# A change to a kernel

A Trainium2 kernel in Tile. Each change is traced through the code before it is run; then its result is given, and at the end why.

## The inputs

From the reference program:

~~~python
D_MODEL = 1024
BATCH = 1
SEQ = 256
DEPTH = 2
D_CONV = D_MODEL // 2
D_POOL = D_MODEL // 2
CONV_K = 31
POOL_WINDOWS = (2, 4, 8, 16)
N_POOL_GROUPS = len(POOL_WINDOWS)
POOL_GROUP = D_POOL // N_POOL_GROUPS
POOL_OUT_GROUP = D_MODEL // N_POOL_GROUPS
N_BRANCHES = 2
D_IN = 2 * D_CONV + D_POOL + N_BRANCHES * D_MODEL
N_EXPERT_GROUPS = 4
EXPERTS_PER_GROUP = 8
N_EXPERTS = N_EXPERT_GROUPS * EXPERTS_PER_GROUP
TOP_K = 2
D_EXPERT = D_MODEL // 4
N_MOD = 6
EPS = 1e-6
kernel_name = "hybrid_conformer_pool_hmoe_adaln"
_drawn_inputs = setup_inputs
def setup_inputs(seed: int = 0) -> dict:
    key = jax.random.key(seed)
    ks = jax.random.split(key, 24)
    f32 = jnp.float32
    nrm = lambda k, shape, scale: (jax.random.normal(k, shape, f32) * scale)
    return {
        "x": nrm(ks[0], (BATCH, SEQ, D_MODEL), 1.0),
        "c": nrm(ks[1], (BATCH, D_MODEL), 1.0),
        "mixer_norm_g": 1.0 + nrm(ks[2], (DEPTH, D_MODEL), 0.05),
        "w_ada": nrm(ks[3], (DEPTH, D_MODEL, N_MOD * D_MODEL), 0.5 * D_MODEL ** -0.5),
        "b_ada": nrm(ks[4], (DEPTH, N_MOD * D_MODEL), 0.02),
        "w_in": nrm(ks[5], (DEPTH, D_MODEL, D_IN), D_MODEL ** -0.5),
        "conv_w": nrm(ks[6], (DEPTH, CONV_K, D_CONV), CONV_K ** -0.5),
        "conv_b": nrm(ks[7], (DEPTH, D_CONV), 0.02),
        "conv_ln_g": 1.0 + nrm(ks[8], (DEPTH, D_CONV), 0.05),
        "conv_ln_b": nrm(ks[9], (DEPTH, D_CONV), 0.02),
        "w_conv_out": nrm(ks[10], (DEPTH, D_CONV, D_MODEL), D_CONV ** -0.5),
        "b_conv_out": nrm(ks[11], (DEPTH, D_MODEL), 0.02),
        "pool_w": nrm(ks[12], (DEPTH, N_POOL_GROUPS, POOL_GROUP, POOL_OUT_GROUP), POOL_GROUP ** -0.5),
        "pool_scale": 1.0 + nrm(ks[13], (DEPTH, D_MODEL), 0.1),
        "w_out": nrm(ks[14], (DEPTH, D_MODEL, D_MODEL), D_MODEL ** -0.5),
        "ffn_norm_g": 1.0 + nrm(ks[15], (DEPTH, D_MODEL), 0.05),
        "w_router_group": nrm(ks[16], (DEPTH, D_MODEL, N_EXPERT_GROUPS), D_MODEL ** -0.5),
        "b_router_group": nrm(ks[17], (DEPTH, N_EXPERT_GROUPS), 0.01),
        "w_router_expert": nrm(ks[18], (DEPTH, D_MODEL, N_EXPERTS), D_MODEL ** -0.5),
        "b_router_expert": nrm(ks[19], (DEPTH, N_EXPERTS), 0.01),
        "w_expert_gate": nrm(ks[20], (DEPTH, N_EXPERTS, D_MODEL, D_EXPERT), D_MODEL ** -0.5),
        "w_expert_up": nrm(ks[21], (DEPTH, N_EXPERTS, D_MODEL, D_EXPERT), D_MODEL ** -0.5),
        "w_expert_down": nrm(ks[22], (DEPTH, N_EXPERTS, D_EXPERT, D_MODEL), D_EXPERT ** -0.5),
        "final_norm_g": 1.0 + nrm(ks[23], (D_MODEL,), 0.05),
    }
def setup_inputs(seed=0):
    import zlib
    import numpy as np
    out = dict(_drawn_inputs(seed))
    spreads = {}
    factors = {'mixer_norm_g': 2.668,
     'conv_b': 5.169,
     'conv_ln_g': 3.905,
     'conv_ln_b': 7.336,
     'b_conv_out': 6.111,
     'b_router_group': 25.222,
     'b_router_expert': 19.291}
    for name, (base, spread) in spreads.items():
        noise = np.random.default_rng([zlib.crc32(name.encode()), seed]).standard_normal(out[name].shape)
        drawn = base * np.exp(spread * noise) if base else spread * noise
        out[name] = __import__('jax').numpy.asarray(drawn.astype(out[name].dtype))
    for name, factor in factors.items():
        out[name] = (out[name] * factor).astype(out[name].dtype)
    return out
~~~

## The kernel

This version passes the check below. Parts that the changes do not touch are left out, as marked.

~~~python
from contextlib import ExitStack
import concourse.bass as bass
import concourse.tile as tile
from concourse import mybir
from concourse._compat import with_exitstack
F32 = mybir.dt.float32
F32R = mybir.dt.float32r
BF = mybir.dt.bfloat16
I32 = mybir.dt.int32
U32 = mybir.dt.uint32
AF = mybir.ActivationFunctionType
OP = mybir.AluOpType
AX = mybir.AxisListType
E = mybir.EngineType
PSUM = bass.MemoryType.PSUM
P = 128
D = 1024
KC = D // P
SEQ = 256
TT = SEQ // P
DEPTH = 2
DCONV = 512
CONV_K = 31
WINDOWS = (2, 4, 8, 16)
NG = 4
EPG = 8
NE = NG * EPG
DE = 256
EPS = 1e-6
CAP = 64
SPC = 256
NCHUNK = NE * CAP // SPC
RING = 13
NSLOT = RING + 2
RC = 8 + NE
BIG = 3.0e38
TAPS1, TAPS2 = 7, 6
ON_DVE = {0, 2, 4, 6, 8, 30, 32, 34, 36, 38}
@with_exitstack
def trunk(ctx, tc, x, c, mixer_norm_g, w_ada, b_ada, w_in, conv_w, conv_b, conv_ln_g, conv_ln_b,
          w_conv_out, b_conv_out, pool_w, pool_scale, w_out, ffn_norm_g,
          w_router_group, b_router_group, w_router_expert, b_router_expert,
          w_expert_gate, w_expert_up, w_expert_down, final_norm_g, out):
    nc = tc.nc
    cst = ctx.enter_context(tc.tile_pool(name="cst", bufs=1))
    ring = ctx.enter_context(tc.tile_pool(name="ring", bufs=RING))
    work = ctx.enter_context(tc.tile_pool(name="work", bufs=1))
    two = ctx.enter_context(tc.tile_pool(name="two", bufs=2))
    psA = ctx.enter_context(tc.tile_pool(name="psA", bufs=2, space=PSUM))
    psB = ctx.enter_context(tc.tile_pool(name="psB", bufs=2, space=PSUM))
    psT = ctx.enter_context(tc.tile_pool(name="psT", bufs=1, space=PSUM))
    psD = ctx.enter_context(tc.tile_pool(name="psD", bufs=3, space=PSUM))
    def pa(shape):
        return psA.tile(shape, F32, name="pa", tag="pa")
    def pb(shape):
        return psB.tile(shape, F32, name="pb", tag="pb")
    def pt(shape):
        return psT.tile(shape, F32, name="pt", tag="pt")
    def pd(shape):
        return psD.tile(shape, F32, name="pd", tag="pd")
    stream = []
    order = {}
    ordinal = []
    tiles = {}
    small = []
    extra = {}
    state = {"issued": 0, "done": -1, "mixers": -1}
    def plan(key, src, shape, slot=None):
        order[key] = len(stream)
        ordinal.append((ordinal[-1] if ordinal else 0) + (slot is None))
        stream.append((key, src, shape, slot))
    def trickle():
        if small:
            dst, src = small.pop(0)
            nc.sync.dma_start(out=dst, in_=src)
    def fits(i):
        key, _, _, slot = stream[i]
        if slot is None:
            return ordinal[i] - (ordinal[state["done"]] if state["done"] >= 0 else 0) <= RING
        return extra.get(slot, -1) <= state["done"] and state["mixers"] >= key[1]
    def issue():
        while state["issued"] < len(stream) and fits(state["issued"]):
            key, src, (a, b), slot = stream[state["issued"]]
            if slot is None:
                t = ring.tile([P, 2048], F32, name="wt", tag="wt")
            else:
                t = work.tile([P, 2048], F32, name="wx", tag=slot)
                extra[slot] = state["issued"]
            v = t[:, :a * b].rearrange("p (a b) -> p a b", b=b)
            nc.sync.dma_start(out=v, in_=src)
            tiles[key] = v
            state["issued"] += 1
            trickle()
    def need(*keys):
        return [tiles[k] for k in keys]
    def done(key):
        state["done"] = max(state["done"], order[key])
        issue()
    def plan_ada(l, m):
        v = w_ada[l].rearrange("(p k) n -> p k n", k=KC)
        for i in range(4):
            plan(("ada", l, m, i), v[:, 2 * i:2 * i + 2, m * D:(m + 1) * D], (2, D))
    def plan_in(l, g):
        v = w_in[l].rearrange("(p k) n -> p k n", k=KC)
        for i in range(2):
            if g < 2:
                c = g * 512 + i * 256
                yield ("in", l, g, i), v[:, :, c:c + 256], (KC, 256)
            else:
                yield ("in", l, g, i), v[:, 4 * i:4 * i + 4, g * 512:(g + 1) * 512], (4, 512)
    def plan_out(l):
        for nm, w, n in (("co", w_conv_out, 2), ("wo", w_out, 4)):
            v = w[l].rearrange("(j p) n -> p j n", p=P)
            for i in range(n):
                plan((nm, l, i), v[:, 2 * i:2 * i + 2, :], (2, D))
    def plan_pair(l, e):
        ents = []
        for nm, w in (("eg", w_expert_gate), ("eu", w_expert_up)):
            for j in range(2):
                ents.append(((nm, l, e + j), w[l, e + j].rearrange("(p k) h -> p k h", k=KC), (KC, DE)))
        for j in range(2):
            ents.append((("ed", l, e + j), w_expert_down[l, e + j].rearrange("(j p) n -> p j n", p=P), (2, D)))
        for i, (key, src, shape) in enumerate(ents):
            q = 3 * e + i
            slot = {RING: "X0", RING + 1: "wh"}.get(q % NSLOT) if q < 3 * NE - NSLOT else None
            plan(key, src, shape, slot)
    groups = [1, 0, 2, 5, 6, 3, 4]
    pre = {0: [(0, 0), (0, 1)], 1: []}
    fill = {0: {1: [(0, 2)]}, 1: {0: [(1, 2)]}}
    in_seq = {}
    late = {l: [(l, 3), (l, 4)] for l in range(DEPTH)}
    post = {0: [(0, 5), (1, 0), (1, 1)], 1: [(1, 5)]}
    for l in range(DEPTH):
        for a in pre[l]:
            plan_ada(*a)
        ents = [e for g in groups for e in plan_in(l, g)]
        ents[1], ents[2] = ents[2], ents[1]
        in_seq[l] = [e[0] for e in ents]
        for n, e in enumerate(ents):
            plan(*e)
            for a in fill[l].get(n, []):
                plan_ada(*a)
            if n == 12:
                plan(("pw", l), pool_w[l].rearrange("g c o -> c g o"), (4, 256))
        for a in late[l]:
            plan_ada(*a)
        plan_out(l)
        for a in post[l]:
            plan_ada(*a)
        for e in range(0, NE, 2):
            plan_pair(l, e)
    cT = cst.tile([P, KC], F32, name="cT")
    nc.scalar.dma_start(out=cT, in_=c[0].rearrange("(p k) -> p k", k=KC))
    xs = cst.tile([P, TT, D], F32, name="xs")
    for tt in range(TT):
        nc.scalar.dma_start(out=xs[:, tt, :], in_=x[0, tt * P:(tt + 1) * P, :])
    ident = cst.tile([P, P], F32, name="ident")
    ones = cst.tile([P, P], F32, name="ones")
    tri = cst.tile([P, P], BF, name="tri")
    onesb = cst.tile([P, P], BF, name="onesb")
    Q = cst.tile([P, 2, P], F32, name="Q")
    jmp = work.tile([P, P], I32, name="jmp", tag="xn")
    nc.gpsimd.iota(jmp, pattern=[[1, P]], base=0, channel_multiplier=-1)
    nc.vector.tensor_scalar(ident, jmp, 0.0, None, op0=OP.is_equal)
    nc.vector.tensor_scalar(tri, jmp, 0.0, None, op0=OP.is_gt)
    nc.vector.memset(ones, 1.0)
    nc.vector.memset(onesb, 1.0)
    nc.vector.memset(Q, 0.0)
    for j in range(4):
        nc.vector.memset(Q[32 * j:32 * j + 1, j // 2, :], 1.0)
    io32c = cst.tile([P, NE], F32, name="io32c")
    iog = cst.tile([P, NG, EPG], F32, name="iog")
    eb = cst.tile([P, NE], BF, name="eb")
    io32 = cst.tile([P, NE], F32, name="io32")
    io256 = cst.tile([P, SPC], F32, name="io256")
    ioch = cst.tile([P, NCHUNK], F32, name="ioch")
    for t, n, step in ((io32c, NE, CAP), (io32, NE, 1), (io256, SPC, 1), (ioch, NCHUNK, SPC)):
        nc.gpsimd.iota(t, pattern=[[step, n]], base=CAP if t is io32c else 0, channel_multiplier=0,
                       allow_small_or_imprecise_dtypes=True)
    nc.gpsimd.iota(iog, pattern=[[1, NG], [0, EPG]], base=0, channel_multiplier=0,
                   allow_small_or_imprecise_dtypes=True)
    nc.vector.tensor_scalar(eb, io32, float(CAP) / P, None, op0=OP.mult)
    mhalf = cst.tile([P, 2], F32, name="mhalf")
    nc.vector.memset(mhalf, -0.5)
    deps = cst.tile([P, 1], F32, name="deps")
    nc.vector.memset(deps, EPS)
    rc16 = cst.tile([P, 4, 16], F32, name="rc16")
    io16 = cst.tile([P, 16], F32, name="io16")
    nc.gpsimd.iota(io16, pattern=[[1, 16]], base=1, channel_multiplier=0,
                   allow_small_or_imprecise_dtypes=True)
    for gi, w in enumerate(WINDOWS):
        nc.vector.tensor_scalar(rc16[:, gi, :], io16, float(w), None, op0=OP.min)
    nc.vector.reciprocal(rc16, rc16)
    cact = cst.tile([P, KC], F32, name="cact")
    cb = cst.tile([P, KC, 32], F32, name="cb")
    nc.scalar.activation(cact, cT, AF.Silu)
    nc.vector.tensor_copy(cb, cact[:, :, None].to_broadcast([P, KC, 32]))
    L = [{} for _ in range(DEPTH)]
    def small_ada(l):
        s = L[l]
        s["bcol"] = cst.tile([P, 6, KC], F32, name=f"bcol{l}")
        small.append((s["bcol"], b_ada[l].rearrange("(m p k) -> p m k", p=P, k=KC)))
        for nm, v in (("mg", mixer_norm_g), ("fg", ffn_norm_g)):
            s[nm] = cst.tile([P, KC], F32, name=f"{nm}{l}")
            small.append((s[nm], v[l].rearrange("(p k) -> p k", k=KC)))
        for nm in ("A1", "B1", "A2", "B2"):
            s[nm] = cst.tile([P, KC], F32, name=f"{nm}{l}")
    def small_mix(l):
        s = L[l]
        rt = work.tile([P, 2 * P + D], F32, name="rows", tag="hT")
        rows = rt[:, :2 * P].rearrange("p (a c) -> p a c", c=P)
        nc.gpsimd.memset(rows, 0.0)
        s["brow"] = rt[:, 2 * P:]
        for z in (0, 64):
            small.append((s["brow"][z:z + 1, :], b_ada[l:l + 1, 2 * D:3 * D]))
        small.append((rows[:124, 0, :], conv_w[l].rearrange("k (j c) -> (k j) c", c=P)))
        o = 0
        for v in (conv_b, conv_ln_g, conv_ln_b, b_conv_out, pool_scale):
            n = v.shape[1] // P
            small.append((rows[o:o + n, 1, :], v[l].rearrange("(j c) -> j c", c=P)))
            o += n
        s["wr"] = wr = work.tile([P, KC, RC], F32, name="wr")
        nc.gpsimd.memset(wr, 0.0)
        small.append((wr[:, :, :NG], w_router_group[l].rearrange("(p k) g -> p k g", k=KC)))
        small.append((wr[:, :, EPG:], w_router_expert[l].rearrange("(p k) g -> p k g", k=KC)))
        s["br"] = work.tile([P, RC], F32, name="br")
        nc.gpsimd.memset(s["br"], -BIG)
        small.append((s["br"][:, :NG], b_router_group[l:l + 1, :].to_broadcast([P, NG])))
        small.append((s["br"][:, EPG:], b_router_expert[l:l + 1, :].to_broadcast([P, NE])))
        s["rows"] = rows
    def vec_cols(l):
        s = L[l]
        p = pt([P, 2, P])
        for i in range(2):
            nc.tensor.transpose(p[:, i, :], s["rows"][:, i, :], ident)
        col = work.tile([P, 152], F32, name="cols")
        nc.vector.tensor_copy(col[:, :124], p[:, 0, :124])
        nc.vector.tensor_copy(col[:, 124:], p[:, 1, :28])
        s["cw"] = col[:, :124].rearrange("p (k j) -> p k j", j=4)
        s["cb"], s["lg"], s["lb"] = (col[:, i:i + 4] for i in (124, 128, 132))
        s["bo"], s["ps"] = (col[:, i:i + 8] for i in (136, 144))
    def halves(v, h):
        return v.rearrange("p (m k) -> p m k", k=KC)[:, :, 4 * h:4 * h + 4]
    pending = []
    def flush(keep=None):
        held = []
        while pending:
            m, f = pending.pop(0)
            if m == keep:
                held.append((m, f))
            else:
                f()
        pending.extend(held)
    def ada(l, m):
        ada_mm(l, m)
        flush()
    def ada_mm(l, m):
        for _ in ada_gen(l, m):
            pass
    def ada_gen(l, m):
        s = L[l]
        row = m in (2, 5)
        ps = pd([P, 512])
        for i in range(4):
            w, = need(("ada", l, m, i))
            for a in range(2):
                for h in range(2):
                    j = 64 * h + 32 * a
                    nc.tensor.matmul(ps[j:j + 32, :], cb[:, 2 * i + a, :], halves(w[:, a, :], h),
                                     start=i == 0, stop=i == 3)
                    yield
            done(("ada", l, m, i))
        part = two.tile([P, 512], F32, name="part", bufs=3)
        nc.scalar.copy(part, ps)
        if row:
            pv = part.rearrange("p (m k) -> p m k", k=4)
            for h in range(2):
                r = slice(64 * h, 64 * h + 1)
                nc.gpsimd.tensor_tensor(pv[r], pv[r], halves(s["brow"][r], h), op=OP.add)
        def fin():
            if row:
                s["g1" if m == 2 else "g2"] = g = work.tile([P, D], F32, name="gb")
                for h in range(2):
                    p = pd([P, 512])
                    nc.tensor.matmul(p, Q[:, h, :], part, start=True, stop=True)
                    nc.scalar.copy(halves(g, h), p)
                return
            p = pt([P, 4, P])
            pk = part.rearrange("p (m k) -> p k m", k=4)
            for k in range(4):
                nc.tensor.transpose(p[:, k, :], pk[:, k, :], ident)
            nm = {0: "B1", 1: "A1", 3: "B2", 4: "A2"}[m]
            nc.vector.tensor_reduce(out=s[nm].rearrange("p (h k) -> p k h", h=2),
                                    in_=p[:, :, ::32].rearrange("p k (h a) -> p k h a", h=2), axis=AX.X, op=OP.add)
            nc.vector.tensor_tensor(s[nm], s[nm], s["bcol"][:, m, :], op=OP.add)
            if nm[0] == "A":
                nc.vector.scalar_tensor_tensor(s[nm], s[nm], 1.0, s["mg" if nm == "A1" else "fg"],
                                               op0=OP.add, op1=OP.mult)
        pending.append((m, fin))
    def square(tt, h, dst, ss):
        hs = slice(h * 512, (h + 1) * 512)
        nc.scalar.activation(dst[:, hs], xs[:, tt, hs], AF.Square, scale=float(D) ** -0.5, accum_out=ss[:, h:h + 1])
    def rms_scale(tt, dst, ss=None):
        if ss is None:
            ss = two.tile([P, 2], F32, name="ss")
            for h in range(2):
                square(tt, h, dst, ss)
        sm = two.tile([P, 1], F32, name="sm")
        nc.vector.scalar_tensor_tensor(sm, ss[:, 0:1], ss[:, 1:2], deps, op0=OP.add, op1=OP.add)
        rs = two.tile([P, 1], F32, name="rs", bufs=4)
        nc.gpsimd.tensor_tensor(rs, sm, mhalf[:, :1], op=OP.pow)
        return rs
    def rms(tt, dst):
        nc.vector.tensor_scalar(dst, xs[:, tt, :], rms_scale(tt, dst), None, op0=OP.mult)
    def transposes(tt, xn, hT, A, B):
        v = xn[:, tt, :].rearrange("p (m k) -> p k m", k=KC)
        for h in range(2):
            p = (pa if h == 0 else pb)([P, 4, P])
            for kk in range(4):
                nc.tensor.transpose(p[:, kk, :], v[:, 4 * h + kk, :], ident)
# ... lines 321 to 328 left out
    def mm3(o, ah, al, bh, bl, start, stop):
        nc.tensor.matmul(o, ah, bh, start=start, stop=False, skip_group_check=True)
        nc.tensor.matmul(o, ah, bl, start=False, stop=False, skip_group_check=True)
        nc.tensor.matmul(o, al, bh, start=False, stop=stop, skip_group_check=True)
    def mixer(l, mix):
        s = L[l]
        xn = work.tile([P, TT, D], F32, name="xn")
        hT = work.tile([P, 2, KC, SEQ], F32R, name="hhl", tag="big")
        for tt in range(TT):
            rms(tt, xn[:, tt, :])
        for h in range(2):
            ft = (mix, work)[h].tile([P, TT, 4, P], F32, name="hf", tag=("acc", "t1")[h])
            for tt in range(TT):
                v = xn[:, tt, :].rearrange("p (m k) -> p k m", k=KC)
                ts = slice(tt * P, (tt + 1) * P)
                p = (pa if h == 0 else pb)([P, 4, P])
                f = ft[:, tt]
                for kk in range(4):
# ... lines 347 to 353 left out
                        nc.vector.tensor_scalar(f[:, kk, :], p[:, kk, :], s["A1"][:, k:k + 1], s["B1"][:, k:k + 1],
                                                op0=OP.mult, op1=OP.add)
# ... lines 356 to 358 left out
        vpad = work.tile([P, 4, 30 + SEQ], F32, name="vpad")
        upad = work.tile([P, 4, 16 + SEQ], F32, name="upad", tag="gb")
        nc.gpsimd.memset(vpad[:, :, :30], 0.0)
        nc.gpsimd.memset(upad[:, :, :16], 0.0)
        sg = work.tile([P, 4, SEQ], F32, name="sg", tag="t1")
        acc = mix.tile([P, 4, SEQ], F32, name="acc")
        st = {}
        seq = in_seq[l] + [("co", l, i) for i in range(2)] + [("wo", l, i) for i in range(4)]
        bufs = [tuple(work.tile([P, 2, 1024], F32R, name=nm, tag=tag) for nm, tag in pair)
                for pair in ((("whi0", "xn"), ("wlo0", "wl0")), (("whi1", "wh"), ("wlo1", "wl1")))]
        sp = {}
        def do_split(n, hf):
            if n >= len(seq):
                return
            w = tiles[seq[n]]
            b = w.shape[2] // 2
            hi, lo = sp[n, hf] = [t[:, hf, :].rearrange("p (a b) -> p a b", b=b) for t in bufs[n % 2]]
            wv = w[:, :, hf * b:(hf + 1) * b]
            nc.scalar.copy(hi, wv)
            eng = nc.vector if 2 * n + hf in ON_DVE else nc.gpsimd
            eng.tensor_tensor(lo, wv, hi.bitcast(F32), op=OP.subtract)
            if hf:
                done(seq[n])
        def mms(n, hf):
            hi, lo = sp.pop((n, hf))
            if n < 4:
# ... lines 385 to 417 left out
        def conv(q):
            c = 0 if q < 4 else min(TAPS1 * (q - 4), 26) if q < 8 else 26 + TAPS2 * (q - 8)
            d = 0 if q < 4 else min(TAPS1 * (q - 3), 26) if q < 8 else 26 + TAPS2 * (q - 7)
            for t, j in taps[c:26 if q == 7 else d]:
                src = vpad[:, j, t:t + SEQ]
                w = s["cw"][:, t, j:j + 1]
                if t == 0:
                    nc.vector.tensor_scalar(acc[:, j, :], src, w, s["cb"][:, j:j + 1], op0=OP.mult, op1=OP.add)
                else:
                    nc.vector.scalar_tensor_tensor(acc[:, j, :], src, w, acc[:, j, :], op0=OP.mult, op1=OP.add)
        n16 = 16 + SEQ
        def pw_of(i):
            return st["pw"][:, 3:7] if i % 2 else st["pw"][:, 0:4]
        def pool_sum(i):
            if i == 0:
                st["pw"] = work.tile([P, 7, n16], F32, name="pw", tag="hT")
            prev = pw_of(i - 1) if i else upad
            d = 1 << i
            lo = (1, 3, 7, 16)[i]
            nc.gpsimd.tensor_tensor(pw_of(i)[:, i:, lo:], prev[:, i:, lo:], prev[:, i:, lo - d:n16 - d], op=OP.add)
        def pool_mean(i):
            if i == 0:
                st["pooled"] = work.tile([P, 4, SEQ], F32, name="pooled", tag="t1")
            cur = pw_of(i)
            nc.vector.scalar_tensor_tensor(st["pooled"][:, i, 16:], cur[:, i, 32:], 1.0 / WINDOWS[i], upad[:, i, 32:],
                                           op0=OP.mult, op1=OP.subtract)
            f = two.tile([P, 16], F32, name="f16")
            nc.vector.tensor_tensor(f, cur[:, i, 16:32], rc16[:, i, :], op=OP.mult)
            nc.vector.tensor_tensor(st["pooled"][:, i, :16], f, upad[:, i, 16:32], op=OP.subtract)
        def pool_out(m2):
            pw = tiles["pw", l]
            p = pd([P, 2, SEQ])
            for q in range(2):
                nc.tensor.matmul(p[:, q, :], pw[:, m2, q * P:(q + 1) * P], st["pooled"][:, m2, :],
                                 start=True, stop=True)
            for q in range(2):
                m = 2 * m2 + q
                nc.vector.scalar_tensor_tensor(st["mixed"][:, m, :], p[:, q, :], s["ps"][:, m:m + 1],
                                               st["mixed"][:, m, :], op0=OP.mult, op1=OP.mult)
        def ln_a():
            pm = pd([P, SEQ])
            for j in range(4):
                nc.tensor.matmul(pm, ones, acc[:, j, :], start=j == 0, stop=j == 3)
            nc.vector.scalar_tensor_tensor(acc, pm[:, None, :].to_broadcast([P, 4, SEQ]), -1.0 / DCONV, acc,
                                           op0=OP.mult, op1=OP.add)
            sq = work.tile([P, 4, SEQ], F32, name="sq", tag="vpad")
            nc.scalar.activation(sq, acc, AF.Square)
            st["sq"] = sq
        def ln_b():
            pv = pt([P, TT])
            for tt in range(TT):
                for j in range(4):
                    nc.tensor.matmul(pv[:, tt:tt + 1], st["sq"][:, j, tt * P:(tt + 1) * P], ones[:, :1],
                                     start=j == 0, stop=j == 3)
            ve = two.tile([P, TT], F32, name="ve")
            nc.vector.tensor_scalar(ve, pv, 1.0 / DCONV, EPS, op0=OP.mult, op1=OP.add)
            rs = two.tile([P, TT], F32, name="rs2")
            nc.gpsimd.tensor_tensor(rs, ve, mhalf, op=OP.pow)
            rb = work.tile([P, TT, P], F32, name="rb", tag="vpad")
            for tt in range(TT):
                nc.vector.tensor_scalar(rb[:, tt, :], ones, rs[:, tt:tt + 1], None, op0=OP.mult)
            st["rb"] = rb
        def ln_c():
            pr = pd([P, SEQ])
            for tt in range(TT):
                nc.tensor.matmul(pr[:, tt * P:(tt + 1) * P], st["rb"][:, tt, :], ident, start=True, stop=True)
            nc.vector.tensor_tensor(acc, acc, pr[:, None, :].to_broadcast([P, 4, SEQ]), op=OP.mult)
            ah = work.tile([P, 4, SEQ], F32R, name="ah", tag="vpad")
            al = work.tile([P, 4, SEQ], F32R, name="al", tag="t1")
            for j in range(4):
                nc.scalar.activation(acc[:, j, :], acc[:, j, :], AF.Silu, bias=s["lb"][:, j:j + 1],
                                     scale=s["lg"][:, j:j + 1])
                nc.scalar.copy(ah[:, j, :], acc[:, j, :])
                nc.vector.tensor_tensor(al[:, j, :], acc[:, j, :], ah[:, j, :].bitcast(F32), op=OP.subtract)
            st["ah"], st["al"] = ah, al
        with tc.manual_schedule(engines={E.PE, E.DVE, E.Activation, E.Pool}):
            for n in range(2):
                for hf in range(2):
                    do_split(n, hf)
            for n in range(14):
                if n == 6:
                    st["mixed"] = work.tile([P, 8, SEQ], F32, name="mixed", tag="X0")
                if n == 10:
                    st["ga"] = work.tile([P, 8, SEQ], F32, name="ga", tag="hT")
                for hf in range(2):
                    mms(n, hf)
                    if n == 0 and hf == 1:
                        vec_cols(l)
                    if n == 11:
                        for m2 in (2 * hf, 2 * hf + 1):
                            pool_out(m2)
                        if hf:
                            done(("pw", l))
                    if n == 13:
                        (ln_b, ln_c)[hf]()
                    conv(2 * n + hf)
                    if hf == 0 and 7 <= n <= 10:
                        pool_mean(n - 7)
                    do_split(n + 2, hf)
                    if hf == 0 and 6 <= n <= 9:
                        pool_sum(n - 6)
                if n == 12:
                    ln_a()
                evac(n)
                if n % 2:
                    flush(2 if n < 11 else None)
                for a in fill[l].get(n, []):
                    ada_mm(*a)
                if n == 7 and l + 1 < DEPTH:
                    small_ada(l + 1)
            for a in late[l]:
                ada_mm(*a)
            mhl = work.tile([P, 2, 8, SEQ], F32R, name="mhl", tag="big")
            ah, al = st["ah"], st["al"]
            cps = [(pa if q % 2 == 0 else pb)([P, 2, SEQ]) for q in range(4)]
            mt4 = mix.tile([P, 4, SEQ], F32, name="mt4", tag="acc")
            def mixed(m2):
                for q in (2 * m2, 2 * m2 + 1):
                    t = mt4[:, q % 4, :]
                    nc.vector.scalar_tensor_tensor(t, cps[q // 2][:, q % 2, :], s["bo"][:, q:q + 1], st["ga"][:, q, :],
                                                   op0=OP.add, op1=OP.mult)
                    nc.gpsimd.tensor_tensor(t, st["mixed"][:, q, :], t, op=OP.add)
                for q in (2 * m2, 2 * m2 + 1):
                    t = mt4[:, q % 4, :]
                    nc.scalar.copy(mhl[:, 0, q, :], t)
                    nc.vector.tensor_tensor(mhl[:, 1, q, :], t, mhl[:, 0, q, :].bitcast(F32), op=OP.subtract)
            for i in range(2):
                for m in range(8):
                    hi, lo = sp[14 + i, m // 4]
                    ms = slice(m % 4 * P, (m % 4 + 1) * P)
                    for jj in range(2):
                        j = 2 * i + jj
                        mm3(cps[m // 2][:, m % 2, :], hi[:, jj, ms], lo[:, jj, ms], ah[:, j, :], al[:, j, :],
                            j == 0 and m % 2 == 0, j == 3)
                    if i == 1 and m in (1, 4):
                        mixed(m // 2 if m == 1 else 1)
                    if m % 4 == 3:
                        do_split(16 + i, m // 4)
                if i == 0:
                    flush()
            ps = [[pd([P, 512]), pd([P, 512])], [pd([P, 512]), pt([P, 512])]]
            def out_mm(i, tt, hs=range(2)):
                ts = slice(tt * P, (tt + 1) * P)
                for h in hs:
                    hi, lo = sp[16 + i, h]
                    for mm in range(2):
                        m = 2 * i + mm
                        mm3(ps[tt][h], mhl[:, 0, m, ts], mhl[:, 1, m, ts], hi[:, mm, :], lo[:, mm, :], m == 0, m == 7)
            def out_add(tt, hs=range(2)):
                for h in hs:
                    hs = slice(h * 512, (h + 1) * 512)
                    t = two.tile([P, 512], F32, name="ot", tag="part", bufs=3)
                    nc.vector.tensor_tensor(t, ps[tt][h], s["g1"][:, hs], op=OP.mult)
                    nc.vector.tensor_tensor(xs[:, tt, hs], xs[:, tt, hs], t, op=OP.add)
            for i in range(2):
                mixed(i + 2)
                for tt in range(TT):
                    out_mm(i, tt)
                    if tt == 1:
                        do_split(18 + i, 0)
                        do_split(18 + i, 1)
            router_prep(l)
        return out_mm, out_add
    def router_prep(l):
        s = L[l]
        b2 = work.tile([P, KC, RC], F32, name="b2", tag="t1")
        nc.vector.tensor_tensor(b2, s["wr"], s["B2"][:, :, None].to_broadcast([P, KC, RC]), op=OP.mult)
        b2s = two.tile([P, RC], F32, name="b2s", bufs=1)
        nc.vector.tensor_reduce(out=b2s, in_=b2.rearrange("p k e -> p e k"), axis=AX.X, op=OP.add)
        p = pd([P, RC])
        nc.tensor.matmul(p, ones, b2s, start=True, stop=True)
        s["lb2"] = work.tile([P, RC], F32, name="lb2")
        nc.vector.tensor_tensor(s["lb2"], p, s["br"], op=OP.add)
        nc.vector.tensor_tensor(s["wr"], s["wr"], s["A2"][:, :, None].to_broadcast([P, KC, RC]), op=OP.mult)
    def route(l, moe, out_mm, out_add):
        s = L[l]
        xT = work.tile([P, KC, SEQ], F32, name="xT", tag="hT")
        xhl = work.tile([P, 2, TT, D], F32R, name="xhl", tag="big")
        scr = work.tile([P, TT, D], F32, name="scr", tag="xn")
        rtile = work.tile([P, 4 * (30 + SEQ)], F32, name="rtile", tag="vpad")
        rtop = [0]
        def rt(name, shape, dt=F32):
            n = 1
            for d in shape[1:]:
                n *= d
            w = n // 2 if dt == BF else n
            v = rtile[:, rtop[0]:rtop[0] + w]
            rtop[0] += w
            if dt != F32:
                v = v.bitcast(dt)
            return v.rearrange(*{2: ("p a -> p a",), 3: ("p (a b) -> p a b",), 4: ("p (a b c) -> p a b c",)}[len(shape)],
                               **dict(zip("abc"[:len(shape) - 2], shape[1:-1])))
        lg = rt("lg", [P, TT, RC])
        gm = rt("gm", [P, TT, 8])
# ... lines 612 to 618 left out
        O = rt("O", [P, TT, 2, NE])
# ... lines 620 to 623 left out
        slot = rt("slot", [P, TT, 2])
        G2 = work.tile([P, 2, TT, SPC], F32R, name="G2", tag="t1")
        rss = []
        rp = []
        gens = [ada_gen(*a) for a in post[l]]
        def fill(n):
            while n and gens:
                if next(gens[0], 0) == 0:
                    gens.pop(0)
                else:
                    n -= 1
        sss = [two.tile([P, 2], F32, name="ss") for _ in range(TT)]
        tps, rps = {}, {}
        def trans(tt):
            v = xs[:, tt, :].rearrange("p (m k) -> p k m", k=KC)
            tps[tt] = [pa([P, 4, P]), pb([P, 4, P])]
            for h in range(2):
                for kk in range(4):
                    nc.tensor.transpose(tps[tt][h][:, kk, :], v[:, 4 * h + kk, :], ident)
        def evac(tt):
            ts = slice(tt * P, (tt + 1) * P)
            nc.scalar.copy(xT[:, :4, ts], tps[tt][0])
            nc.vector.tensor_copy(xT[:, 4:, ts], tps[tt][1])
        def xn_hi(tt, a):
            if a:
                nc.scalar.copy(xhl[:, 0, tt, :], scr[:, tt, :])
            else:
                nc.scalar.activation(scr[:, tt, :], xs[:, tt, :], AF.Identity, scale=rss[tt])
        def xn_lo(tt, h):
            hs = slice(h * 512, (h + 1) * 512)
            nc.gpsimd.tensor_tensor(xhl[:, 1, tt, hs], scr[:, tt, hs], xhl[:, 0, tt, hs].bitcast(F32), op=OP.subtract)
        def router(tt):
            p = rps[tt] = pa([P, RC])
            for k in range(KC):
                nc.tensor.matmul(p, xT[:, k, tt * P:(tt + 1) * P], s["wr"][:, k, :], start=k == 0, stop=k == KC - 1)
        def topk_a(tt):
            p = rps[tt]
            nc.vector.scalar_tensor_tensor(lg[:, tt, :], p, rss[tt], s["lb2"], op0=OP.mult, op1=OP.add)
            nc.vector.max(out=gm[:, tt, :], in_=lg[:, tt, :EPG])
            nc.vector.max_index(out=gx[:, tt, :], in_max=gm[:, tt, :], in_values=lg[:, tt, :EPG])
            nc.vector.tensor_copy(gi[:, tt:tt + 1], gx[:, tt, 0:1])
            nc.vector.tensor_scalar(pen[:, tt, :], iog.rearrange("p g e -> p (g e)"), gi[:, tt:tt + 1], -BIG,
                                    op0=OP.not_equal, op1=OP.mult)
        def topk_b(tt):
            nc.vector.tensor_tensor(lm[:, tt, :], lg[:, tt, EPG:], pen[:, tt, :], op=OP.add)
            nc.vector.max(out=em[:, tt, :], in_=lm[:, tt, :])
            nc.vector.max_index(out=ex[:, tt, :], in_max=em[:, tt, :], in_values=lm[:, tt, :])
            nc.vector.tensor_copy(ei[:, tt, :], ex[:, tt, 0:2])
            nc.vector.tensor_tensor(O[:, tt], io32[:, None, :].to_broadcast([P, 2, NE]),
                                    ei[:, tt, :, None].to_broadcast([P, 2, NE]), op=OP.is_equal)
            nc.vector.tensor_tensor(O12[:, tt, :], O[:, tt, 0], O[:, tt, 1], op=OP.add)
        def count(tt):
            rp.append(pb([P, NE]))
            nc.tensor.matmul(rp[tt], onesb, eb, start=True, stop=False)
            for t2 in range(tt):
                nc.tensor.matmul(rp[tt], onesb, O12[:, t2, :], start=False, stop=False)
            nc.tensor.matmul(rp[tt], tri, O12[:, tt, :], start=False, stop=True)
        def place(tt):
            nc.vector.tensor_tensor(ov[:, tt, :], rp[tt], io32c, op=OP.is_ge)
            nc.vector.scalar_tensor_tensor(px[:, tt, :], ov[:, tt, :], 4096.0, rp[tt], op0=OP.mult, op1=OP.add)
            nc.vector.tensor_tensor(po[:, tt], O[:, tt], px[:, tt, None, :].to_broadcast([P, 2, NE]), op=OP.mult)
            nc.vector.tensor_reduce(out=slot[:, tt, :], in_=po[:, tt], axis=AX.X, op=OP.add)
            onehot(G2[:, 0], tt, slot[:, tt, :])
# ... lines 687 to 705 left out
        s["brow"] = work.tile([P, D], F32, name="brow", tag="wl1")
# ... lines 707 to 734 left out
    def onehot(G, tt, sl):
        nc.vector.tensor_scalar(G[:, tt, :], io256, sl[:, 0:1], None, op0=OP.is_equal)
        nc.vector.scalar_tensor_tensor(G[:, tt, :], io256, sl[:, 1:2], G[:, tt, :].bitcast(F32),
                                       op0=OP.is_equal, op1=OP.add)
# ... lines 739 to 754 left out
        nc.vector.tensor_tensor(slc, r["slot"][:, :, :, None].to_broadcast([P, TT, 2, NCHUNK]),
                                ioch[:, None, None, :].to_broadcast([P, TT, 2, NCHUNK]), op=OP.subtract)
# ... lines 757 to 767 left out
        wt = rt("wt", [P, TT, 2])
        nc.vector.tensor_tensor(wt, pe, dn.to_broadcast([P, TT, 2]), op=OP.mult)
# ... lines 770 to 777 left out
        for tt in range(TT):
# ... lines 779 to 784 left out
    def overflow(l, r, moe):
# ... lines 786 to 788 left out
        with tc.If(flag > 0):
            xn = work.tile([P, TT, D], F32, name="xo", tag="wl1")
            hT = work.tile([P, KC, SEQ], F32, name="hT")
# ... lines 792 to 795 left out
            for e in range(NE):
                ps = [pb([P, 2, DE]) for _ in range(TT)]
                for i, wsrc in enumerate((w_expert_gate, w_expert_up)):
                    w = work.tile([P, KC, DE], F32, name="wgu", tag="wl1")
# ... lines 800 to 804 left out
                wd = work.tile([P, 2, D], F32, name="wd", tag="wl1")
                nc.gpsimd.dma_start(out=wd, in_=w_expert_down[l, e].rearrange("(j p) n -> p j n", p=P))
                for tt in range(TT):
                    p = ps[tt]
                    sl = moe.tile([P, DE], F32, name="sl")
# ... lines 810 to 816 left out
                    aT = moe.tile([P, 2, P], F32, name="aT")
                    nc.vector.tensor_copy(aT, q)
                    for n in range(2):
# ... lines 820 to 823 left out
                        t = two.tile([P, 512], F32, name="ot", tag="part", bufs=3)
                        nc.vector.tensor_tensor(t, o, s["g2"][:, ns], op=OP.mult)
                        nc.vector.tensor_tensor(xs[:, tt, ns], xs[:, tt, ns], t, op=OP.add)
    def experts(l, r, moe):
# ... lines 828 to 831 left out
        def chunk(ch):
            if ch < NCHUNK:
                Gs[ch] = r["G2"][:, ch % 2]
                XTs[ch] = work.tile([P, KC, SPC], F32, name="XT", tag=f"wl{ch % 2}")
                for tt in range(TT):
                    if ch:
                        onehot(Gs[ch], tt, r["slc"][:, tt, :, ch])
# ... lines 839 to 856 left out
                    nc.vector.tensor_scalar(XTs[ch][:, k, :], p[:, kk, :], s["A2"][:, k:k + 1], s["B2"][:, k:k + 1],
                                            op0=OP.mult, op1=OP.add)
        def prep_a(b):
            if b >= nb:
                return
            G, so = Gs[b // 2], (b % 2) * P
            q = pt([P, TT, P])
            for tt in range(TT):
                nc.tensor.transpose(q[:, tt, :], G[:, tt, so:so + P].bitcast(F32), ident)
            GTs[b] = moe.tile([P, TT, P], F32R, name="GT", bufs=2)
            nc.vector.tensor_copy(GTs[b], q)
        def prep_b(b):
            if b >= nb:
                return
            G, so = Gs[b // 2], (b % 2) * P
            w = pt([P, 1])
            for tt in range(TT):
                for j in range(2):
                    nc.tensor.matmul(w[64 * j:64 * j + 64, :], G[:, tt, so + 64 * j:so + 64 * j + 64].bitcast(F32),
                                     r["comb"][:, tt, 2 * b + j:2 * b + j + 1], start=tt == 0, stop=tt == TT - 1)
            wss[b] = moe.tile([P, 1], F32, name="ws", bufs=2)
            nc.vector.tensor_copy(wss[b], w)
        def scatter(b, part):
            if b < 0:
                return
            h, tt = divmod(part, 2)
            hs = slice(h * 512, (h + 1) * 512)
            o = pd([P, 512])
            nc.tensor.matmul(o, GTs[b][:, tt, :], ys[b][0][:, hs], start=True, stop=False)
            nc.tensor.matmul(o, GTs[b][:, tt, :], ys[b][1][:, hs], start=False, stop=True)
            nc.vector.tensor_tensor(xs[:, tt, hs], xs[:, tt, hs], o, op=OP.add)
        def down(b, n):
            wd = need(*(("ed", l, 2 * b + j) for j in range(2)))
            ns = slice(n * 512, (n + 1) * 512)
            o = pd([P, 512])
            for h in range(2):
                for j in range(2):
                    nc.tensor.matmul(o[64 * j:64 * j + 64, :], aTs[b][:, h, 64 * j:64 * j + 64], wd[j][:, h, ns],
                                     start=h == 0, stop=h == 1)
            yh, yl = ys[b]
            y = two.tile([P, 512], F32, name="y", tag="part", bufs=3)
            nc.vector.tensor_tensor(y, o, s["g2"][:, ns], op=OP.mult)
            nc.scalar.copy(yh[:, ns], y)
            nc.vector.tensor_tensor(yl[:, ns], y, yh[:, ns].bitcast(F32), op=OP.subtract)
        aTs = {}
        def blocks():
          with tc.manual_schedule(engines={E.PE}):
            for b in range(nb):
# ... lines 905 to 910 left out
                XT = XTs[b // 2]
                for i, nm in enumerate(("eg", "eu")):
                    w = need(*((nm, l, 2 * b + j) for j in range(2)))
                    for k in range(KC):
                        for j in range(2):
                            nc.tensor.matmul(p[64 * j:64 * j + 64, i, :], XT[:, k, so + 64 * j:so + 64 * j + 64],
                                             w[j][:, k, :], start=k == 0, stop=k == KC - 1)
                    done((nm, l, 2 * b + 1))
                    if b == 0:
                        if nm == "eg":
                            prep_b(0)
                        else:
                            r["fill"](100)
                            flush()
                            prep_a(0)
                sl = moe.tile([P, DE], F32, name="sl", bufs=1)
# ... lines 927 to 930 left out
                scatter(b - 1, 1)
                q = pt([P, 2, P])
                for h in range(2):
                    nc.tensor.transpose(q[:, h, :], sl[:, h * P:(h + 1) * P], ident)
                aTs[b] = moe.tile([P, 2, P], F32, name="aT", bufs=1)
# ... lines 936 to 939 left out
                prep_a(b + 1)
                yhl = work.tile([P, 2, D], F32R, name="yhl", tag="xn")
                ys[b] = (yhl[:, 0, :], yhl[:, 1, :])
                down(b, 0)
                prep_b(b + 1)
                down(b, 1)
                done(("ed", l, 2 * b + 1))
                if b == 5 and l + 1 < DEPTH:
                    small_mix(l + 1)
                if l + 1 == DEPTH and b in (5, 9):
                    final_gain(b)
            for part in range(4):
                scatter(nb - 1, part)
        chunk(0)
        for kp in range(4):
            gather(0, kp)
        weights(l, r)
        return blocks
    fin_g = {}
    def final_gain(b):
        if b == 5:
            fz = work.tile([P, 2, D], F32, name="fz", tag="hT")
            fin_g["row"], fin_g["b"] = fz[:, 0, :], fz[:, 1, :]
            nc.gpsimd.memset(fin_g["row"], 0.0)
            nc.scalar.dma_start(out=fin_g["row"][0:1, :], in_=final_norm_g.rearrange("(a n) -> a n", a=1))
        else:
            for h in range(2):
                p = pd([P, 512])
                nc.tensor.matmul(p, Q[:, 0, :], fin_g["row"][:, h * 512:(h + 1) * 512], start=True, stop=True)
                nc.scalar.copy(fin_g["b"][:, h * 512:(h + 1) * 512], p)
    small_ada(0)
    small_mix(0)
    issue()
    for l in range(DEPTH):
        for a in pre[l]:
            ada(*a)
        with tc.tile_pool(name=f"mix{l}", bufs=1) as mix:
            outs = mixer(l, mix)
        with tc.tile_pool(name=f"moe{l}", bufs=1) as moe:
# ... lines 979 to 982 left out
    xn = work.tile([P, TT, D], F32, name="xn")
    for tt in range(TT):
        rs = rms_scale(tt, xn[:, tt, :])
        for h in range(2):
            hs = slice(h * 512, (h + 1) * 512)
            nc.vector.scalar_tensor_tensor(xn[:, tt, hs], xs[:, tt, hs], rs, fin_g["b"][:, hs], op0=OP.mult, op1=OP.mult)
            nc.sync.dma_start(out=out[0, tt * P:(tt + 1) * P, hs], in_=xn[:, tt, hs])
_INS = ['x', 'c', 'mixer_norm_g', 'w_ada', 'b_ada', 'w_in', 'conv_w', 'conv_b', 'conv_ln_g', 'conv_ln_b',
# ... lines 991 to 993 left out
_OUTS = [((1, SEQ, D), 'float32')]
def kernel(**inputs):
# ... lines 996 to 1000 left out
    for name in _INS:
        a = _np.ascontiguousarray(inputs[name])
        arrays[f"in_{name}_dram"] = a
        args.append(nc.dram_tensor(f"in_{name}_dram", a.shape, mybir.dt.from_np(a.dtype), kind="ExternalInput").ap())
    for i, (shape, dtype) in enumerate(_OUTS):
        dt = mybir.dt.from_np(_np.dtype(dtype))
        args.append(nc.dram_tensor(f"out_{i}_dram", shape, dt, kind="ExternalOutput").ap())
# ... lines 1008 to 1012 left out
~~~

## The check

Each version is built for the chip and then run in the instruction-level simulator with its race detector on. The run must end, and the outputs must be finite and agree with the reference within bounds. A version can fail by a data race, a semaphore race, a deadlock, NaN or inf, wrong values, a read of memory that it has not written, or a refusal by the build. The simulator fills memory that was never written with NaN and refuses most reads of bytes that still belong to an earlier tile. Tile gives a tile its slot at its first write; tiles of one tag take their slots in the order in which the code first writes them, while other ready work may be reordered; a deadlock over slots is found when the kernel is built.

## Change 1, to the kernel above

~~~diff
--- before.py
+++ after.py
@@ -34,6 +34,8 @@
 NSLOT = RING + 2
 RC = 8 + NE
 BIG = 3.0e38
+LF = (4, 3, 3, 2)
+CF = (2, 2, 0, 0, 3, 3, 3, 3)
 TAPS1, TAPS2 = 7, 6
 ON_DVE = {0, 2, 4, 6, 8, 30, 32, 34, 36, 38}
 @with_exitstack
@@ -93,8 +95,11 @@
             trickle()
     def need(*keys):
         return [tiles[k] for k in keys]
+    finished = set()
     def done(key):
-        state["done"] = max(state["done"], order[key])
+        finished.add(key)
+        while state["done"] + 1 < len(stream) and stream[state["done"] + 1][0] in finished:
+            state["done"] += 1
         issue()
     def plan_ada(l, m):
         v = w_ada[l].rearrange("(p k) n -> p k n", k=KC)
@@ -112,7 +117,7 @@
         for nm, w, n in (("co", w_conv_out, 2), ("wo", w_out, 4)):
             v = w[l].rearrange("(j p) n -> p j n", p=P)
             for i in range(n):
-                plan((nm, l, i), v[:, 2 * i:2 * i + 2, :], (2, D))
+                yield (nm, l, i), v[:, 2 * i:2 * i + 2, :], (2, D)
     def plan_pair(l, e):
         ents = []
         for nm, w in (("eg", w_expert_gate), ("eu", w_expert_up)):
@@ -128,7 +133,7 @@
     pre = {0: [(0, 0), (0, 1)], 1: []}
     fill = {0: {1: [(0, 2)]}, 1: {0: [(1, 2)]}}
     in_seq = {}
-    late = {l: [(l, 3), (l, 4)] for l in range(DEPTH)}
+    late = {l: {("co", l, 0): [(l, 3)], ("co", l, 1): [(l, 4)]} for l in range(DEPTH)}
     post = {0: [(0, 5), (1, 0), (1, 1)], 1: [(1, 5)]}
     for l in range(DEPTH):
         for a in pre[l]:
@@ -142,9 +147,10 @@
                 plan_ada(*a)
             if n == 12:
                 plan(("pw", l), pool_w[l].rearrange("g c o -> c g o"), (4, 256))
-        for a in late[l]:
-            plan_ada(*a)
-        plan_out(l)
+        for e in plan_out(l):
+            plan(*e)
+            for a in late[l].get(e[0], []):
+                plan_ada(*a)
         for a in post[l]:
             plan_ada(*a)
         for e in range(0, NE, 2):
@@ -293,6 +299,42 @@
             nc.vector.tensor_reduce(out=s[nm].rearrange("p (h k) -> p k h", h=2),
                                     in_=p[:, :, ::32].rearrange("p k (h a) -> p k h a", h=2), axis=AX.X, op=OP.add)
             nc.vector.tensor_tensor(s[nm], s[nm], s["bcol"][:, m, :], op=OP.add)
+            if nm[0] == "A":
+                nc.vector.scalar_tensor_tensor(s[nm], s[nm], 1.0, s["mg" if nm == "A1" else "fg"],
+                                               op0=OP.add, op1=OP.mult)
+        pending.append((m, fin))
+    def ada_dve(l, m):
+        s = L[l]
+        row = m in (2, 5)
+        acc = [two.tile([P, 512], F32, name="part", bufs=3).rearrange("p (m k) -> p m k", k=4) for _ in range(2)]
+        for i in range(4):
+            w, = need(("ada", l, m, i))
+            for a in range(2):
+                k = 2 * i + a
+                for h in range(2):
+                    if k or h:
+                        yield
+                    src = halves(w[:, a, :], h)
+                    if k == 0:
+                        nc.vector.tensor_scalar(acc[h], src, cact[:, k:k + 1], None, op0=OP.mult)
+                    else:
+                        nc.vector.scalar_tensor_tensor(acc[h], src, cact[:, k:k + 1], acc[h], op0=OP.mult, op1=OP.add)
+            done(("ada", l, m, i))
+        def fin():
+            if row:
+                s["g1" if m == 2 else "g2"] = g = work.tile([P, D], F32, name="gb")
+                for h in range(2):
+                    r = slice(64 * h, 64 * h + 1)
+                    nc.gpsimd.tensor_tensor(acc[h][r], acc[h][r], halves(s["brow"][r], h), op=OP.add)
+                    p = pd([P, 512])
+                    nc.tensor.matmul(p, ones, acc[h].rearrange("p m k -> p (m k)"), start=True, stop=True)
+                    nc.scalar.copy(halves(g, h), p)
+                return
+            p = pt([P, KC])
+            for k in range(KC):
+                nc.tensor.matmul(p[:, k:k + 1], acc[k // 4][:, :, k % 4], ones[:, :1], start=True, stop=True)
+            nm = {0: "B1", 1: "A1", 3: "B2", 4: "A2"}[m]
+            nc.vector.tensor_tensor(s[nm], p, s["bcol"][:, m, :], op=OP.add)
             if nm[0] == "A":
                 nc.vector.scalar_tensor_tensor(s[nm], s[nm], 1.0, s["mg" if nm == "A1" else "fg"],
                                                op0=OP.add, op1=OP.mult)
@@ -490,6 +532,12 @@
                 nc.scalar.copy(ah[:, j, :], acc[:, j, :])
                 nc.vector.tensor_tensor(al[:, j, :], acc[:, j, :], ah[:, j, :].bitcast(F32), op=OP.subtract)
             st["ah"], st["al"] = ah, al
+        gens = [ada_dve(*a) for v in late[l].values() for a in v]
+        def step(n):
+            while n and gens:
+                n -= 1
+                if next(gens[0], 0) == 0:
+                    gens.pop(0)
         with tc.manual_schedule(engines={E.PE, E.DVE, E.Activation, E.Pool}):
             for n in range(2):
                 for hf in range(2):
@@ -514,6 +562,8 @@
                     if hf == 0 and 7 <= n <= 10:
                         pool_mean(n - 7)
                     do_split(n + 2, hf)
+                    if n > 11:
+                        step(LF[2 * n - 24 + hf])
                     if hf == 0 and 6 <= n <= 9:
                         pool_sum(n - 6)
                 if n == 12:
@@ -525,8 +575,6 @@
                     ada_mm(*a)
                 if n == 7 and l + 1 < DEPTH:
                     small_ada(l + 1)
-            for a in late[l]:
-                ada_mm(*a)
             mhl = work.tile([P, 2, 8, SEQ], F32R, name="mhl", tag="big")
             ah, al = st["ah"], st["al"]
             cps = [(pa if q % 2 == 0 else pb)([P, 2, SEQ]) for q in range(4)]
@@ -553,6 +601,8 @@
                         mixed(m // 2 if m == 1 else 1)
                     if m % 4 == 3:
                         do_split(16 + i, m // 4)
+                    if m % 2:
+                        step(CF[4 * i + m // 2])
                 if i == 0:
                     flush()
             ps = [[pd([P, 512]), pd([P, 512])], [pd([P, 512]), pt([P, 512])]]
@@ -573,6 +623,10 @@
                 mixed(i + 2)
                 for tt in range(TT):
                     out_mm(i, tt)
+                    if i == 0:
+                        step((2, 100)[tt])
+                    elif tt == 0:
+                        flush()
                     if tt == 1:
                         do_split(18 + i, 0)
                         do_split(18 + i, 1)
@@ -915,7 +969,8 @@
                         for j in range(2):
                             nc.tensor.matmul(p[64 * j:64 * j + 64, i, :], XT[:, k, so + 64 * j:so + 64 * j + 64],
                                              w[j][:, k, :], start=k == 0, stop=k == KC - 1)
-                    done((nm, l, 2 * b + 1))
+                    for j in range(2):
+                        done((nm, l, 2 * b + j))
                     if b == 0:
                         if nm == "eg":
                             prep_b(0)
@@ -943,7 +998,8 @@
                 down(b, 0)
                 prep_b(b + 1)
                 down(b, 1)
-                done(("ed", l, 2 * b + 1))
+                for j in range(2):
+                    done(("ed", l, 2 * b + j))
                 if b == 5 and l + 1 < DEPTH:
                     small_mix(l + 1)
                 if l + 1 == DEPTH and b in (5, 9):
~~~

### Trace

1. The diff, in order.
- `LF`, `CF`: step counts, sums 12 and 16.
- `done`: now advances only over a contiguous finished prefix of `stream`; gates ring slots, X0 and wh.
- `plan_out` becomes a generator; `late` becomes a dict, so the stream is co0, ada3 x4, co1, ada4 x4, wo0..wo3.
- `ada_dve`: two `part` tiles [128,512] F32 (tag bufs=3), DVE accumulation; `fin` takes `pt([P, KC])` (psT, bufs=1) for m=3 and 4.
- `gens`/`step` in the mixer; calls at n=12,13, in the co loop and in the wo loop; the old `for a in late[l]: ada_mm(*a)` goes.
- A new `flush()` at i==1, tt==0 of the wo loop.
- `experts`: `done` is called for both j of eg, eu and ed.

2. Contiguous `done`. Would a key never finished freeze the prefix? in, co and wo keys finish in `do_split` with hf=1; `pw` at n==11 with hf=1; ada keys in `ada_gen` or `ada_dve`; expert keys now for both j. The swapped `ents[1], ents[2]` also passes through `in_seq`, so the orders agree. Printed calls cover every key.

3. Are the tiles issued when `need` looks them up? At n=12 hf=0 the in tiles through 13 were split at n=11 (`do_split(n + 2, hf)`), and `done(("pw", l))` runs at n=11 hf=1, before that last split. RING=13 then admits co0, ada3 (4), co1, ada4 (4), wo0..wo2, which is exactly 13. wo3 follows once co0 is done. `tiles` therefore holds ada3 and ada4 in time. Closed by `<= RING`.

4. Step counts. `ada_dve` has 4*2*2 = 16 operations and yields before every one but the first, so the 16th `next` runs to the end, appends to `pending` and returns 0. A yield returns None, and `None == 0` is false.
- n=12: 4+3 = 7. n=13: 3+2 = 5, total 12.
- co, i=0: m=1 gives 2, m=3 gives 2, total 16: ada 3 ends and its `fin` is pending. m=5 and m=7 give 0. Then `if i == 0: flush()` runs `fin` for m=3.
- co, i=1: 3+3+3+3 = 12 steps of ada 4.
- wo, i=0: tt=0 gives 2 (14); tt=1 gives `step(100)`, which runs operations 15 and 16. Only here does m=4 enter `pending`.
- wo, i=1, tt=0: `flush()` runs `fin` for m=4.

5. `part` slots. ada 3 holds two of three until its `fin`; its matmuls there are the last readers. ada 4 starts at co i=1 m=1, after that flush in code order, and needs two. The next `part` users, `ot` in `out_add`, come later. No cycle over `part` appears for m=3.

6. Arithmetic of `ada_dve`. With `w` rows viewed as "(p k) n", `cact[:, k]` is the matching scalar for row p*8+k, a [P,1] F32 operand on VectorE, which the Trainium skill allows. The accumulator keeps a partial sum per partition. `ones[:, :1]` as moving operand sums over partitions; the stationary `acc[k // 4][:, :, k % 4]` is [128,128]. Output column k gets partition m, matching `bcol`'s layout "(m p k) -> p m k". Each of the eight matmuls has start=True in one bank. The Trainium skill says `first_mm` clears bits over the bank but not data, and none of the eight accumulates, so the columns survive. Legal and right.

7. PSUM slots of `fin` for m=3. `pt` was last used by `pv` in `ln_b` at n=13 hf=0, read by the DVE `ve` operation there. The slot is free before co i=0 ends. Its readers, the `bcol` add on DVE, wait only on the matmuls. Closes.

8. PSUM slot of `fin` for m=4. psT has bufs=1 and one tag. Who holds it at that point? `ps = [[pd([P, 512]), pd([P, 512])], [pd([P, 512]), pt([P, 512])]]`, so `ps[1][1]` is a `pt` tile. `out_mm(0, 1)` writes both h and thus `ps[1][1]`: first write at wo i=0, tt=1, one step before `step(100)`. Its accumulation group runs from m=0 to m=7 (`m == 0, m == 7`), that is i=0..3. So it is written again by `out_mm(1, 1)`, by i=2 and 3, and read by `out_add(1)`, which the mixer returns for `route`. Its slot is released only after all those accesses.

9. Order around it. The block is `tc.manual_schedule(engines={E.PE, E.DVE, E.Activation, E.Pool})`. PE's code order is `out_mm(0,0)`, `out_mm(0,1)`, `out_mm(1,0)`, the eight matmuls of `fin` for m=4, `out_mm(1,1)`. The `fin` matmuls need the single `pt` slot; the slot needs `out_mm(1,1)`, which stands behind them on PE. That is a cycle.

10. Could PE order bend and save it? `out_mm` for i=3 reads `sp[19, h]`, made by `do_split(19, ...)` at wo i=1, tt=1. Ordinal 2*19+0 = 38 is in `ON_DVE`, so its subtraction is a DVE instruction after the `fin` DVE add `nc.vector.tensor_tensor(s[nm], p, ...)`, which waits on the `fin` matmuls. The cycle returns through DVE: slot, fin, split 38, last `out_mm`, `out_add`, slot.

11. A count that looks similar: `router_prep` takes a fourth `pd` while `ps` holds three. Its matmul is the last PE instruction of the manual block and its dependent DVE operations are the last there, so no pinned instruction of that block behind it is needed to finish `ps`; work after the block may go first. `fin` for m=4 lies in the middle, with `out_mm(1, 1)` behind it, so that escape is not available. Before the change both late `fin`s ran at the co i==0 flush, ahead of the first write of `ps[1][1]`. The unseen parts of `route` cannot give up the slot earlier, because the printed `out_mm(1, 1)` is itself an accessor.

12. Remaining places: the `experts` hunk only adds `done` keys. The row branch of `ada_dve` is unused, since `late` holds only 3 and 4. Nothing there fails earlier.

13. Weighing: one fault, certain on every schedule and in layer 0 already: the `pt` tile of `fin` for m=4 waits for `ps[1][1]`, whose remaining writes wait behind it. The forecast is a deadlock over the psT slot, found when the kernel is built.

Verdict before the run: it deadlocks (chance of passing: 4 in 100).

### Result

The version deadlocked.

~~~text
DeadlockException: Deadlock detected!
Tile wr_5404 (needed by I-5405, InstMemset from kernel.py::229) is waiting for a slot of tag 'wr' (without tag= or offset=, a tile's tag is its name) of pool 'work' (bufs=1); all of that tag's slots are held by wr_137.
Tile br_5406 (needed by I-5407, InstMemset from kernel.py::233) is waiting for a slot of tag 'br' (without tag= or offset=, a tile's tag is its name) of pool 'work' (bufs=1); all of that tag's slots are held by br_139.
Tile wx_2064 (needed by I-2065, InstDMACopy from kernel.py::92) is waiting for a slot of tag 'wh' of pool 'work' (bufs=1); all of that tag's slots are held by whi1_326.
Tile pt_1644 (needed by I-1645, InstMatmult from kernel.py::335) is waiting for a slot of tag 'pt' (without tag= or offset=, a tile's tag is its name) of pool 'psT' (bufs=1); all of that tag's slots are held by pt_1575.
Tile wt_1671 (needed by I-1672, InstDMACopy from kernel.py::92) is waiting for a slot of tag 'wt' (without tag= or offset=, a tile's tag is its name) of pool 'ring' (bufs=13); all of that tag's slots are held by wt_1296, wt_1298, wt_1354, wt_1404, wt_1444, wt_1446, wt_1524, wt_1550, wt_1570, wt_1612, wt_1614, wt_1616, wt_1622.
Tile wx_2314 (needed by I-2315, InstDMACopy from kernel.py::92) is waiting for a slot of tag 'X0' of pool 'work' (bufs=1); all of that tag's slots are held by wx_2062.
If the tiles on a line above must be live at the same time, raise bufs= for their tag or give some of them another tag.
  line 1064, in kernel: with tile.TileContext(nc) as tc:
~~~

## Trying a fix

Steps 8 to 10 found this fault. The message's `pt_1644`, needed by the matmul I-1645 at line 335, is the tile of `fin` for m=4; its holder `pt_1575` fits `ps[1][1]`. The `wr`, `br`, `wh`, `wt` and `X0` lines look like work queued behind. `fin` needs a PSUM slot free there.

~~~diff
--- before.py
+++ after.py
@@ -331,5 +331,5 @@
                     nc.scalar.copy(halves(g, h), p)
                 return
-            p = pt([P, KC])
+            p = (pa if m == 4 else pt)([P, KC])
             for k in range(KC):
                 nc.tensor.matmul(p[:, k:k + 1], acc[k // 4][:, :, k % 4], ones[:, :1], start=True, stop=True)
~~~

The `fin` for m=4 now needs the slot of `cps[0]`, whose last reader is `mixed(0)`, earlier in code, so `out_mm(1, 1)` no longer blocks it. m=3 keeps `pt`, since `cps[0]` and `cps[2]` still hold both psA slots at its flush. The new tile is released by its `bcol` add before `trans` takes psA slots. The remaining risk is a second fault over ring or work slots that this deadlock hid, or a fault in left-out lines; it seems small. Chance of passing: 88 in 100.

The patched version passed the check.

The patch cures the fault for the check: the build ends and the values agree, though the patched version was not run on a chip. It keeps every hunk of the change and gives up only one `psA` slot for a short while. No other printed place needs mending.

## Why change 1 failed

The message names the waiting tile and its holder, and the printed code gives their order. With `bufs=1`, a tile first written inside `tc.manual_schedule` deadlocks if the slot's present holder still has an access that the pinned order puts behind that first write, on the same engine or through work on another engine that waits for it. `ps[1][1]` is that holder in `psT`.

Before the change, both late `fin`s ran at the `if i == 0: flush()` of the co loop, ahead of the first write of `ps[1][1]`.

On a chip. The build stops while the instructions are being ordered, so no program exists and nothing reaches a chip.

The trace in hindsight. The forecast before the run was right. Steps 8 and 9 decided it, and both hold. Recounted: 12 steps at n=12 and 13, 4 in co i=0 (16, ada 3 ends), 12 in co i=1, 2, then the last two; ring 1+4+1+4+3 = 13; 2*19+0 = 38 is in `ON_DVE`. Step 11's view that work after the block may overtake the fourth `pd` was a guess about the builder; the patched version, which keeps that `pd`, settles that it builds. Step 7 rested in part on left-out lines of `mms` and the mixer's `evac`, which might use `pt`; the patched version keeps ada 3 on `pt`, so that doubt closes too.

To carry over. When deferred work is moved later inside a manually ordered block, list for each single-slot PSUM tag the tile live at the new place, and check whether any of that tile's remaining accesses stands behind the moved instructions on the same engine, or waits on another engine for something that does. The same holds for a tag with more slots when all of them are held in this way.
